# A change to a kernel

A Trainium2 kernel in raw Bass. Each change is traced through the code before it is run; then its result is given, and at the end why.

## The inputs

From the reference program:

~~~python
D_MODEL = 1024
BATCH = 1
SEQ = 512
DEPTH = 2
N_MIXERS = 3
N_A = len(range(0, DEPTH, N_MIXERS))
N_B = len(range(1, DEPTH, N_MIXERS))
N_C = len(range(2, DEPTH, N_MIXERS))
N_SUBLAYERS = 3
N_MOD = 3
CONV_WIDTH = 31
N_HEADS = 16
HEAD_DIM = D_MODEL // N_HEADS
Q_BLOCK = 128
POOL_WINDOWS = (2, 4, 8, 16)
POOL_GROUPS = len(POOL_WINDOWS)
POOL_GROUP_DIM = D_MODEL // POOL_GROUPS
D_FF = ((8 * D_MODEL // 3 + 127) // 128) * 128
EPS = 1e-6
kernel_name = "hybrid_conv_stickbreak_pool_macaron"
_drawn_inputs = setup_inputs
def setup_inputs(seed: int = 0) -> dict:
    key = jax.random.key(seed)
    ks = jax.random.split(key, 26)
    n = lambda k, shape, s: jax.random.normal(k, shape, jnp.float32) * s
    D, F, G = D_MODEL, D_FF, POOL_GROUP_DIM
    return {
        "x": n(ks[0], (BATCH, SEQ, D), 1.0),
        "c": n(ks[1], (BATCH, D), 1.0),
        "cond_w": n(ks[2], (D, D), D ** -0.5),
        "cond_b": n(ks[3], (D,), 0.02),
        "ada_w": n(ks[4], (DEPTH, D, N_SUBLAYERS * N_MOD * D), 0.1 * D ** -0.5),
        "ada_b": n(ks[5], (DEPTH, N_SUBLAYERS * N_MOD * D), 0.02),
        "norm_g": 1.0 + n(ks[6], (DEPTH, N_SUBLAYERS, D), 0.02),
        "ffn_w1": n(ks[7], (DEPTH, 2, D, F), D ** -0.5),
        "ffn_w3": n(ks[8], (DEPTH, 2, D, F), D ** -0.5),
        "ffn_w2": n(ks[9], (DEPTH, 2, F, D), F ** -0.5),
        "a_w_in": n(ks[10], (N_A, D, 2 * D), D ** -0.5),
        "a_b_in": n(ks[11], (N_A, 2 * D), 0.02),
        "a_dw": n(ks[12], (N_A, CONV_WIDTH, D), CONV_WIDTH ** -0.5),
        "a_dw_b": n(ks[13], (N_A, D), 0.02),
        "a_ln_g": 1.0 + n(ks[14], (N_A, D), 0.02),
        "a_ln_b": n(ks[15], (N_A, D), 0.02),
        "a_w_out": n(ks[16], (N_A, D, D), D ** -0.5),
        "a_b_out": n(ks[17], (N_A, D), 0.02),
        "b_w_qkv": n(ks[18], (N_B, D, 3 * D), D ** -0.5),
        "b_q_g": 1.0 + n(ks[19], (N_B, HEAD_DIM), 0.02),
        "b_k_g": 1.0 + n(ks[20], (N_B, HEAD_DIM), 0.02),
        "b_w_o": n(ks[21], (N_B, D, D), D ** -0.5),
        "p_w": n(ks[22], (N_C, POOL_GROUPS, G, G), G ** -0.5),
        "p_b": n(ks[23], (N_C, POOL_GROUPS, G), 0.02),
        "p_scale": 1.0 + n(ks[24], (N_C, D), 0.1),
    }
def setup_inputs(seed=0):
    import zlib
    import numpy as np
    out = dict(_drawn_inputs(seed))
    spreads = {}
    factors = {'cond_b': 8.0,
     'a_b_in': 4.394,
     'a_ln_g': 4.194,
     'a_ln_b': 4.71,
     'a_b_out': 2.816,
     'b_q_g': 8.0,
     'b_k_g': 22.63}
    for name, (base, spread) in spreads.items():
        noise = np.random.default_rng([zlib.crc32(name.encode()), seed]).standard_normal(out[name].shape)
        drawn = base * np.exp(spread * noise) if base else spread * noise
        out[name] = __import__('jax').numpy.asarray(drawn.astype(out[name].dtype))
    for name, factor in factors.items():
        out[name] = (out[name] * factor).astype(out[name].dtype)
    return out
~~~

## The kernel

This version passes the check below. Parts that the changes do not touch are left out, as marked.

~~~python
from contextlib import ExitStack
import numpy as np
import concourse.bass as bass
from concourse import mybir
F32 = mybir.dt.float32
F32R = mybir.dt.float32r
ALU = mybir.AluOpType
ACT = mybir.ActivationFunctionType
P = 128
S = 512
D = 1024
F = 2816
KD = D // P
# ... lines 14 to 23 stand in the diff
EXP_LN_SET = 6
NEG = -1.0e30
SLAB = KD * 2 * P
DOWN = HF * P
GW = 512
NFFN = 4
PIECE = [slice(512, 1280), slice(0, 512)]
QL = S + (S - P) + P + (S - 2 * P)
N_UP = [0, 50, 88, 142]
N_DOWN = [n + KF for n in N_UP]
N_CONV = N_DOWN[0] + 2 * KD
N_OUT = N_CONV + KD
N_QKV = N_DOWN[2] + 2 * KD
N_WO = N_QKV + 12
assert N_UP[1] == N_OUT + 4 and N_UP[2] == N_DOWN[1] + 2 * KD and N_UP[3] == N_WO + 4
# ... lines 39 to 51 left out
def trunk(nc, x_in, up_in, down_in, mix_in, ada_in, vec_in, dw_in, dwb_in, con_in, ind_in, sel_in, out):
    ctx = ExitStack()
    with ctx:
        def sb(name, shape, dt=F32):
            return ctx.enter_context(nc.sbuf_tensor(name, shape, dt))
        def sem(name):
            return ctx.enter_context(nc.semaphore(name))
# ... lines 59 to 62 left out
        with nc.sbuf_tensor("sq_tmp", [P, 2, S], F32) as sq_tmp:
            pass
        parts = sb("parts", [P, 2, S], F32R)
        ss = sb("ss", [P, S])
        ada_acc = sb("ada_acc", [P, GW])
        acc_hi, acc_lo = parts[:, 0, :], parts[:, 1, :]
        fac_hi, fac_lo = parts[:, 0, :], parts[:, 1, :]
        ident = sb("ident", [P, P])
        ones = sb("ones", [P, P])
        ones_r = sb("ones_r", [P, P], F32R)
        st_r = sb("st_r", [P, 4], F32R)
        vec = sb("vec", [P, NVEC])
        mods = sb("mods", [P, 2 * 9 * KD])
        e_pre = sb("e_pre", [P, KD])
        e_col = sb("e_col", [P, KD])
# ... lines 78 to 84 stand in the diff
        raw = [raw0, None]
        wsp = [w0, None]
        with ExitStack() as scope:
            def ov(name, shape, dt=F32):
                return scope.enter_context(nc.sbuf_tensor(name, shape, dt))
# ... lines 90 to 92 left out
            g_hi = ov("g_hi", [P, KF, S], F32R)
            g_lo = ov("g_lo", [P, KF, S], F32R)
# ... lines 95 to 97 left out
        with ExitStack() as scope:
# ... lines 99 to 102 left out
            v_sum = ov("v_sum", [P, S])
            prod = ov("prod", [P, KD, S])
            u_blk = ov("u_blk", [P, 2, 4, S + PBM - 1])
# ... lines 106 to 109 left out
        with ExitStack() as scope:
# ... lines 111 to 120 left out
            v_lo = ov("v_lo", [P, 4, D], F32R)
            con = ov("con", [P, 4, P], F32R)
        with ExitStack() as scope:
            ov("pad_d", [P, 3 * SLAB])
            sel = ov("sel", [32, KD, P], F32R)
            y = ov("y", [32, 4, S])
            y_hi = ov("y_hi", [32, S], F32R)
            y_lo = ov("y_lo", [32, S], F32R)
            sel_f = ov("sel_f", [32, KD, P])
            con_f = ov("con_f", [P, 4, P])
            ind = ov("ind", [P, KD, 32])
        ps = ctx.enter_context(nc.psum_tensor("ps", [P, 8, S], F32))
        pair = [[ps[:, 0, :], ps[:, 1, :]], [ps[:, 2, :], ps[:, 3, :]]]
        down_ps = [ps[:, 4, :], ps[:, 5, :]]
# ... lines 135 to 140 stand in the diff
        stage_s = [sem(f"stage_in{i}") for i in range(6)]
        raw_s = [sem("raw0_in"), sem("raw1_in")]
        ada_s = sem("ada_in")
        dw_s = sem("dw_in")
        con_s = sem("con_in")
# ... lines 146 to 149 left out
        slab_done = sem("slab_done")
        half_done = sem("half_done")
        ada_step = sem("ada_step")
        start_pe = sem("start_pe")
        acch_done = sem("acch_done")
        accl_done = sem("accl_done")
        ada_sum = sem("ada_sum")
        mod_done = sem("mod_done")
# ... lines 158 to 164 stand in the diff
        fac_step = sem("fac_step")
        facr_step = sem("facr_step")
        gs_done = sem("gs_done")
        gate_done = sem("gate_done")
# ... lines 169 to 181 left out
        u_done = sem("u_done")
        ublk_s = [sem(f"ublk_in{i}") for i in range(2)]
# ... lines 184 to 190 left out
        tapp_done = sem("tapp_done")
        v_done = sem("v_done")
        pad_done = sem("pad_done")
        vsum_step = sem("vsum_step")
        mean_done = sem("mean_done")
        vc_done = sem("vc_done")
# ... lines 197 to 226 left out
        def mod(layer, sub, which, i=0, n=KD):
            at = ((layer * 3 + sub) * 3 + which) * KD + i
            return mods[:, at:at + n]
        def f32(ap):
            return ap.bitcast(F32)
        def z_of(t, p):
            base = 3 * S * (t % 2)
# ... lines 234 to 245 stand in the diff
        def _(sp):
            def load(n, src, cols=SLAB):
                if n >= 2:
                    sp.wait_ge(lo_done, n - 1)
                sp.dma_start(raw[n % 2][:, 0:cols], src).then_inc(raw_s[n % 2], 16)
            def load_ada(a):
                sp.wait_ge(ada_step, 4 * a + (STEP0 - 48))
                sp.dma_start(ada_raw[:, :, :].rearrange("p k n -> p (k n)"), ada_in[a, :, :]).then_inc(ada_s, 16)
            def up_loads(j, i, ada):
                for s in range(2):
                    sp.wait_ge(lo_done, N_UP[j] + 2 * i + s + 1)
                    sp.dma_start(raw[s][:, :], up_in[KF * j + 2 * i + 2 + s, :, :]).then_inc(raw_s[s], 16)
                    if ada:
                        load_ada(2 * (Q_FFN[j] + i) + s)
            def ffn_loads(j):
# ... lines 261 to 271 left out
                for lo_i, hi_i in ((1, 7), (7, KD)) if j == 0 else ((1, KD),):
                    with sp.Fori(lo_i, hi_i) as i:
                        for s in range(2):
                            sp.wait_ge(lo_done, N_DOWN[j] + 2 * i - 1 + s)
# ... lines 276 to 279 left out
            sp.dma_start(vec[:, :], vec_in).then_inc(vec_s, 16)
            sp.dma_start(ident[:, :], con_in[:, 0, :]).then_inc(vec_s, 16)
            for a in range(12):
                g = a // 2 - 3
                if a >= 6:
                    sp.wait_ge(ada_step, sum(START_ROWS[:g]) + (START_ROWS[g] if a % 2 else 4))
                if a >= 6 and a % 2:
                    sp.wait_ge(start_pe, g + 1)
                sp.dma_start(stage[a % 6][:, :, :].rearrange("p k n -> p (k n)"), ada_in[a, :, :]) \
                    .then_inc(stage_s[a % 6], 16)
                if a == 5:
                    for i in range(2):
                        sp.dma_start(x[:, 4 * i:4 * i + 4, :], x_in[:, 4 * i:4 * i + 4, :]).then_inc(x_in_s[i], 16)
# ... lines 293 to 308 stand in the diff
            sp.dma_start(dw[:, :, :], dw_in).then_inc(dw_s, 16)
# ... lines 310 to 316 stand in the diff
                load(N_UP[1] + s, up_in[KF + s, :, :])
            ffn_loads(1)
            for s in range(2):
                load(N_UP[2] + s, up_in[2 * KF + s, :, :])
            ffn_loads(2)
            for s in range(12):
                load(N_QKV + s, mix_in[12 + s, :, :])
                if s == 1:
                    sp.wait_ge(x_done, 4 * KD)
                    sp.dma_start(con_f[:, :, :], con_in).then_inc(con_s, 16)
                    sp.dma_start(ind[:, :, :], ind_in).then_inc(con_s, 16)
                    sp.dma_start(sel_f[:, :, :], sel_in).then_inc(con_s, 16)
            load(N_WO, mix_in[24, :, :])
            sp.wait_ge(cum_done, 2 * HEADS)
# ... lines 331 to 335 left out
            for d in range(KD):
                sp.wait_ge(x_done, 5 * KD + d + 1)
                sp.dma_start(out[:, d, :], x[:, d, :]).then_inc(out_s, 16)
            sp.wait_ge(out_s, 16 * KD)
        @block.gpsimd
        def _(pool):
            pool.memset(eps_col, EPS).then_inc(ones_done, 1)
            pool.memset(ones[:, :], 1.0).then_inc(ones_done, 1)
            def squares(m, c):
                if c == 0 or c == KD - 1:
                    return
                pool.wait_ge(sq_done, KD * m + c + 1)
                if c > 1:
                    pool.wait_ge(ss_step, ss_steps(m) + c - 1)
                a = sq_tmp[:, 0, :] if c == 1 else ss[:, :]
                pool.tensor_tensor(ss[:, :], a, sq_tmp[:, c % 2, :], ALU.add).then_inc(ss_step, 1)
            def h_odds(m):
                for c in range(1, KD, 2):
                    pool.wait_ge(hhi_done, KD * m + c + 1)
                    pool.tensor_tensor(h_lo[:, c, :], t_buf(c), f32(h_hi[:, c, :]), ALU.subtract) \
                        .then_inc(h_odd_done, 1)
            def acc_lows(j, n):
                with pool.Fori(0, n) as i:
                    pool.wait_ge(acch_done, i + (N_SPLIT[j] + 1))
                    pool.tensor_tensor(acc_lo, ada_acc[:, :], f32(acc_hi), ALU.subtract).then_inc(accl_done, 1)
# ... lines 361 to 364 left out
            for c in range(KD):
                squares(1, c)
            h_odds(1)
            def v_add(c):
# ... lines 369 to 374 stand in the diff
            pool.wait_ge(dw_s, 32)
            def tap_matrices(c):
                if c >= 2:
                    pool.wait_ge(tapp_done, c - 1)
                n = 4 * PB[c]
                pool.tensor_tensor(
                    taps_w[:, c % 2, 0:n * 32].rearrange("p (t m) -> p t m", t=n),
# ... lines 382 to 399 stand in the diff
                h_odds(m)
                if m < 5:
                    acc_lows(m - 2, min(Q_BODIES[m - 2], 10))
            def sp_low(t):
# ... lines 404 to 406 left out
                pool.tensor_tensor(sp_lo[:, PIECE[0]], sp_abs[:, t % 2, PIECE[0]], f32(sp_hi[:, PIECE[0]]),
                                   ALU.subtract).then_inc(splo_b_done, 1)
            def a_low(t):
# ... lines 410 to 412 left out
                pool.tensor_tensor(a_lo[:, :], a_f[:, :], f32(a_hi[:, :]), ALU.subtract).then_inc(alo_done, 1)
# ... lines 414 to 422 left out
        def _(act):
            def hi(n, cols=SLAB):
                act.wait_ge(raw_s[n % 2], 16 * (n // 2 + 1))
                if n >= 2:
                    act.wait_ge(slab_done, n - 1)
# ... lines 428 to 436 stand in the diff
            def table():
# ... lines 438 to 443 stand in the diff
            def h_his(m, layer, sub):
                for c in range(KD):
                    act.wait_ge(t_done, KD * m + c + 1)
                    shift = mod(layer, sub, 0, c, 1)
# ... lines 448 to 453 left out
            def up_step(j, i, s, split=True, ada=False):
# ... lines 455 to 458 left out
                act.wait_ge(slab_done, n + 1)
                act.activation(act_tmp[:, s, :], pair[s][0], ACT.Silu).then_inc(silu_done, 1)
# ... lines 461 to 465 left out
            def ffn(j, m, nxt, last=False):
# ... lines 467 to 482 left out
                for d in range(KD):
# ... lines 484 to 488 left out
                    if not last:
                        square(m, d, x[:, d, :], x_done, KD * max(0, m - 2) + d + 1)
                if not last:
                    hi(nxt + 1)
            act.wait_ge(ones_done, 2)
            act.activation(st[:, 21:22], ones[:, 0:1], ACT.Silu)
            act.wait_ge(mod_done, 2)
            act.activation(e_col[:, :], e_pre[:, :], ACT.Silu).then_inc(e_done, 1)
            for c in range(KD):
                square(0, c, x[:, c, :], x_in_s[c // 4], 16)
            table()
            root(0)
            hi(N_UP[0])
            hi(N_UP[0] + 1)
            h_his(0, 0, 0)
# ... lines 504 to 515 stand in the diff
                if c >= 1:
# ... lines 517 to 526 stand in the diff
                act.activation(t_buf(c), t_buf(c), ACT.Silu, scale=vcol("ln_g", c),
                               bias=vcol("ln_b", c)).then_inc(yact_done, 1)
                act.wait_ge(yact_done, c + 1)
                act.activation(h_hi[:, c, :], t_buf(c), ACT.Copy).then_inc(hhi_done, 1)
            def out_steps(n0, m, nxt):
                for i in range(4):
                    if i < 2:
                        hi(n0 + i + 2)
                    elif i == 2:
                        hi(nxt)
                    for d in (2 * i, 2 * i + 1):
                        square(m, d, x[:, d, :], x_done, KD * (m - 2) + d + 1)
                hi(nxt + 1)
# ... lines 540 to 549 left out
            def y_root(g):
                act.wait_ge(yv_done, g + 1)
                act.activation(y[:, 1, :], y[:, 0, :], ACT.Sqrt).then_inc(ysq_done, 1)
            for s in range(12):
                if s < 11:
                    hi(N_QKV + s + 2)
                if s < 8:
                    for c in (2 * s, 2 * s + 1):
# ... lines 558 to 560 left out
                        act.activation(sq_tmp[:, c % 2, :], qk[:, c, :], ACT.Square).then_inc(qksq_done, 1)
                else:
                    act.wait_ge(slab_done, N_QKV + s + 1)
# ... lines 564 to 571 left out
            def o_high(t):
                act.wait_ge(av_done, t + 1)
                q = slice(HD * (t % 2), HD * (t % 2) + HD)
                act.activation(h_hi[q, t // 2, :], ps[q, 6 + t % 2, :], ACT.Copy).then_inc(ohi_done, 1)
# ... lines 576 to 584 left out
            for t in range(HEADS):
                if t == 0:
                    act.wait_ge(bc_done, 2 * KD)
                for p in range(2):
# ... lines 589 to 596 left out
                    act.activation(w, w, ACT.Ln, bias=ones[:, 0:1]).then_inc(ln_step, 1)
# ... lines 598 to 611 left out
        def _(dve):
            def lo(n, cols=SLAB):
                dve.wait_ge(hi_done, n + 1)
                dve.tensor_tensor(wsp[n % 2][:, 1, 0:cols], raw[n % 2][:, 0:cols], f32(wsp[n % 2][:, 0, 0:cols]), ALU.subtract) \
                    .then_inc(lo_done, 1)
            def ada_half(q, s, buf, acc, rows=4):
                for k in range(rows):
# ... lines 619 to 621 left out
                    if s == 0 and k == 0:
                        dve.tensor_scalar(acc, buf[:, k, :], w, None, ALU.mult).then_inc(ada_step, 1)
                    else:
                        dve.wait_ge(ada_step, a)
                        dve.scalar_tensor_tensor(out=acc, in0=buf[:, k, :], scalar=w, in1=acc, op0=ALU.mult,
                                                 op1=ALU.add).then_inc(ada_step, 1)
            def ada_take(q):
                dve.wait_ge(ada_sum, q + 1)
                if isinstance(q, int) and q < 2:
                    dst, b = e_pre[:, 4 * q:4 * q + 4], vcol("cond_b", 4 * q, 4)
                else:
# ... lines 633 to 642 stand in the diff
                dve.wait_ge(vec_step, 4 * m + 3)
                dve.scalar_tensor_tensor(out=y1, in0=y1, scalar=-0.5, in1=vv, op0=ALU.mult, op1=ALU.mult) \
                    .then_inc(vec_step, 1)
                dve.wait_ge(vec_step, 4 * m + 4)
                dve.scalar_tensor_tensor(out=sd, in0=y1, scalar=1.5, in1=y0, op0=ALU.add, op1=ALU.mult) \
# ... lines 648 to 650 left out
                for part in range(2):
                    if part == 1:
                        dve.tensor_tensor(y0, sd, f32(st_r[:, :]), ALU.subtract).then_inc(facr_step, 1)
                    dve.wait_ge(facr_step, 2 * m + part + 1)
                    dve.tensor_tensor(
# ... lines 656 to 658 left out
                        ALU.mult).then_inc(rdiag_done, 1)
            def h_lows(m, layer, sub):
                dve.wait_ge(mod_done, 2 + 18 * layer + 6 * sub + 4)
                dve.scalar_tensor_tensor(out=gs[:, :], in0=mod(layer, sub, 1), scalar=1.0,
                                         in1=vcol("norm_g", (3 * layer + sub) * KD, KD), op0=ALU.add,
                                         op1=ALU.mult).then_inc(gs_done, 1)
# ... lines 665 to 668 left out
                for c in range(0, KD, 2):
                    for b in (c, c + 1):
# ... lines 671 to 674 left out
                        dve.scalar_tensor_tensor(out=t_buf(b), in0=x[:, b, :], scalar=gs[:, b:b + 1],
                                                 in1=row, op0=ALU.mult, op1=ALU.mult).then_inc(t_done, 1)
# ... lines 677 to 680 left out
            def gate(layer, sub, k, factor_):
                dve.wait_ge(mod_done, 2 + 18 * layer + 6 * sub + 6)
                dve.tensor_scalar(gt[:, :], mod(layer, sub, 2), 1.0, factor_, ALU.add, ALU.mult).then_inc(gate_done, 1)
                dve.wait_ge(gate_done, k)
            def x_add(d, src):
                dve.scalar_tensor_tensor(out=x[:, d, :], in0=src, scalar=gt[:, d:d + 1], in1=x[:, d, :],
                                         op0=ALU.mult, op1=ALU.add).then_inc(x_done, 1)
            def up_step(j, i, s, ada, split=True, take=True):
# ... lines 689 to 691 left out
                dve.tensor_tensor(act_tmp[:, s, :], act_tmp[:, s, :], pair[s][1], ALU.mult).then_inc(g_full, 1)
# ... lines 693 to 742 left out
            dve.tensor_copy(ones_r[:, :], ones[:, :]).then_inc(ones_done, 1)
# ... lines 744 to 766 left out
            for b in range(2):
                last = dve.memset(u[:, b, 0:W - 1], 0.0)
                last.then_inc(pad_done, 1)
# ... lines 770 to 774 left out
            def taps(c, lo_t, hi_t):
                for t in range(lo_t, hi_t):
                    src = u[:, c % 2, t:t + S]
                    w = dw[:, c, t:t + 1]
                    dst = v[:, c, :] if t % 2 == 0 else v_odd[:, :]
                    if t == 0:
                        dve.tensor_scalar(dst, src, w, vcol("dw_b", c), ALU.mult, ALU.add).then_inc(tap_step, 1)
                    elif t >= 2:
                        if t == 3:
                            dve.wait_ge(tap_one, c + 1)
                        else:
                            dve.wait_ge(tap_step, tap_steps(c, max(2, t - 1)))
                        dve.scalar_tensor_tensor(out=dst, in0=src, scalar=w, in1=dst, op0=ALU.mult, op1=ALU.add) \
                            .then_inc(tap_step, 1)
            def combine(c):
# ... lines 790 to 795 stand in the diff
                    dve.wait_ge(ublk_s[c % 2], 256 * (c // 2))
                    dve.wait_ge(tap_one, c - 1)
                dve.scalar_tensor_tensor(out=u[:, c % 2, W - 1:], in0=pair[c % 2][0], scalar=vcol("b_in", c),
                                         in1=act_tmp[:, c % 2, :], op0=ALU.add, op1=ALU.mult).then_inc(u_done, 1)
                dve.wait_ge(u_done, c + 1)
# ... lines 801 to 836 stand in the diff
                    dve.tensor_tensor(h_lo[:, b, :], t_buf(b), f32(h_hi[:, b, :]), ALU.subtract) \
                        .then_inc(h_done, 1)
            gate(0, 1, 2, 1.0)
            dve.tensor_tensor(gb[:, :], gt[:, :], vcol("b_out", 0, KD), ALU.mult).then_inc(gb_done, 1)
            dve.wait_ge(gb_done, 1)
            for d in range(KD):
                dve.tensor_scalar(x[:, d, :], x[:, d, :], gb[:, d:d + 1], None, ALU.add).then_inc(bo_step, 1)
            dve.wait_ge(bo_step, KD)
            for i in range(4):
                if i < 2:
                    lo(N_OUT + i + 2)
                elif i == 2:
                    lo(N_UP[1])
                for b in range(2):
                    if b == 0 and i >= 1:
                        dve.wait_ge(half_done, i)
                    else:
                        dve.wait_ge(slab_done, N_OUT + i + 1)
# ... lines 855 to 866 left out
            def head_factors(g):
                dve.wait_ge(ind_done, KD * (g + 1))
                dve.tensor_scalar(y[:, 0, :], ps[0:32, 6 + g, :], 1.0 / HD, EPS, ALU.mult, ALU.add).then_inc(yv_done, 1)
# ... lines 870 to 872 left out
                dve.tensor_tensor(y[:, 3, :], y[:, 2, :], y[:, 2, :], ALU.mult).then_inc(yn_step, 1)
                dve.wait_ge(yn_step, 4 * g + 2)
                dve.scalar_tensor_tensor(out=y[:, 3, :], in0=y[:, 3, :], scalar=-0.5, in1=y[:, 0, :], op0=ALU.mult,
                                         op1=ALU.mult).then_inc(yn_step, 1)
                dve.wait_ge(yn_step, 4 * g + 3)
                dve.scalar_tensor_tensor(out=y[:, 3, :], in0=y[:, 3, :], scalar=1.5, in1=y[:, 2, :], op0=ALU.add,
                                         op1=ALU.mult).then_inc(yn_step, 1)
# ... lines 880 to 884 left out
                dve.tensor_tensor(y_lo[:, :], y[:, 3, :], f32(y_hi[:, :]), ALU.subtract).then_inc(y_done, 1)
# ... lines 886 to 889 left out
            for s in range(12):
# ... lines 891 to 895 left out
                else:
                    for b in range(2):
                        dve.wait_ge(vhi_done, 2 * (s - 8) + b + 1)
                        at = (slice(None), slice(2 * b, 2 * b + 2), slice(256 * (s - 8), 256 * (s - 7)))
# ... lines 900 to 965 left out
            for i in range(4):
                if i < 2:
                    lo(N_WO + i + 2)
                elif i == 2:
                    lo(N_UP[3])
                for b in range(2):
                    if b == 0 and i >= 1:
                        dve.wait_ge(half_done, 3 + i)
                    else:
                        dve.wait_ge(slab_done, N_WO + i + 1)
                    x_add(2 * i + b, pair[i % 2][b])
            h_lows(6, 1, 2)
            lo(N_UP[3] + 1)
            ffn(3, 6, 1, 2, None, last=True)
        @block.tensor
        def _(pe):
            def triple(dst, a_hi_, a_lo_, b_hi_, b_lo_, start, stop):
# ... lines 983 to 992 stand in the diff
                        for b in range(2):
                            last = triple(banks[b], w[:, 0, at[b]], w[:, 1, at[b]], h_hi[:, k, :], h_lo[:, k, :],
                                          k == 0, k == KD - 1)
                        continue
                    pe.wait_ge(hhi_done, KD * m + k + 1)
                    for b in range(2):
                        for part in range(2):
                            pe.matmul(banks[b], w[:, part, at[b]], h_hi[:, k, :], start=(k == 0 and part == 0),
                                      stop=False, skip_group_check=True)
                    if m == 2 or k % 2 == 0:
                        pe.wait_ge(h_done, h_parts(m) + (k if m == 2 else k // 2) + 1)
                    else:
                        pe.wait_ge(h_odd_done, h_odd_parts(m) + k // 2 + 1)
                    for b in range(2):
                        last = pe.matmul(banks[b], w[:, 0, at[b]], h_lo[:, k, :], start=False, stop=(k == KD - 1),
                                         skip_group_check=True)
                return last
            def two_chunks_in_turn(slot, banks):
                w = wsp[slot]
                for b in range(2):
                    for k in range(KD):
                        at = slice((2 * k + b) * P, (2 * k + b + 1) * P)
                        last = triple(banks[b], w[:, 0, at], w[:, 1, at], h_hi[:, k, :], h_lo[:, k, :],
                                      k == 0, k == KD - 1)
                    last.then_inc((half_done, slab_done)[b], 1)
            def stats(m):
                sums(m)
                spread(m)
            def sums(m):
# ... lines 1022 to 1038 stand in the diff
                pe.wait_ge(rdiag_done, 2 * m + 2)
                pe.matmul(row, ones_r[:, :], fac_lo, start=False, stop=True).then_inc(row_done, 1)
            def ada_reduce(q, acc):
                pe.wait_ge(ada_step, 8 * q + (STEP0 - 40))
                for c in range(4):
                    last = pe.matmul(ada_ps[:, 2 * c:2 * c + 1], acc[:, c * P:(c + 1) * P], ones[:, 0:1], start=True, stop=True)
                last.then_inc(ada_sum, 1)
            def ada_reduce_split(n):
                pe.wait_ge(accl_done, n)
                for c in range(4):
                    at = slice(c * P, (c + 1) * P)
                    pe.matmul(ada_ps[:, 2 * c:2 * c + 2], acc_hi[:, at], ones_r[:, 0:2], start=True, stop=False)
                    last = pe.matmul(ada_ps[:, 2 * c:2 * c + 2], acc_lo[:, at], ones_r[:, 0:2], start=False, stop=True)
                last.then_inc(ada_sum, 1)
            def start_group(q, between=None):
# ... lines 1054 to 1059 left out
                for c in range(4):
                    for k in range(START_ROWS[q] - 4, 4):
                        b = e_col[:, 4 + k:5 + k] if q >= 2 else vcol("c", 4 + k)
                        last = pe.matmul(ada_ps[:, 2 * c:2 * c + 1], w[:, k, c * P:(c + 1) * P], b,
                                         start=(c == 0 and k == START_ROWS[q] - 4), stop=False, skip_group_check=True)
                last.then_inc(start_pe, 1)
# ... lines 1066 to 1068 left out
                for c in range(4):
                    last = pe.matmul(ada_ps[:, 2 * c:2 * c + 1], act_tmp[:, q % 2, c * P:(c + 1) * P], ones[:, 0:1],
                                     start=False, stop=True, skip_group_check=True)
                last.then_inc(ada_sum, 1)
            def up_step(j, i, s, m, ada):
                pe.wait_ge(lo_done, N_UP[j] + 2 * i + s + 1)
                reduce_ = (lambda: ada_reduce_split(N_SPLIT[j] + i)) if ada and s == 1 else None
                two_chunks(s, pair[s], m, reduce_).then_inc(slab_done, 1)
            def ffn(j, m):
# ... lines 1078 to 1088 left out
                with pe.Fori(0, KD // 2) as i:
                    for s in range(2):
                        for half in range(2):
# ... lines 1092 to 1094 left out
                            for k in range(HF):
                                at = slice(k * P, (k + 1) * P)
                                f = HF * half + k
                                last = triple(down_ps[s], w[:, 0, at], w[:, 1, at], g_hi[:, f, :], g_lo[:, f, :],
                                              f == 0, f == KF - 1)
                            last.then_inc(slab_done, 1)
# ... lines 1101 to 1109 left out
            start_group(4)
            start_group(5, lambda: spread(0))
            ffn(0, 0)
            stats(1)
            def conv_in(c):
# ... lines 1115 to 1121 stand in the diff
                if c >= 2:
                    pe.wait_ge(v_done, c - 1)
                for t in range(PB[c]):
                    for g in range(4):
                        at = (g * PB[c] + t) * 32
                        last = pe.matmul(ps[32 * g:32 * g + 32, 4 + c % 2, :], taps_w[:, c % 2, at:at + 32],
                                         u_blk[:, c % 2, g, t:t + S], start=(t == 0), stop=(t == PB[c] - 1),
                                         skip_group_check=True)
                last.then_inc(tapp_done, 1)
            for c in range(KD):
# ... lines 1132 to 1143 stand in the diff
                    pe.wait_ge(x_done, KD + 2 * (i - 1))
                if i == 0:
                    two_chunks(0, pair[0], 2).then_inc(slab_done, 1)
                else:
                    two_chunks_in_turn(i % 2, pair[i % 2])
            stats(3)
            ffn(1, 3)
            stats(4)
            ffn(2, 4)
            stats(5)
            def head_sums(c):
                pe.wait_ge(con_s, 48)
                pe.wait_ge(qksq_done, c + 1)
                pe.matmul(ps[0:32, 6 + c // KD, :], ind[:, c % KD, :], sq_tmp[:, c % 2, :], start=(c % KD == 0),
# ... lines 1158 to 1165 left out
            for s in range(12):
                n = N_QKV + s
                pe.wait_ge(lo_done, n + 1)
                if s < 8:
                    two_chunks(s % 2, pair[s % 2], 5 if s == 0 else None).then_inc(slab_done, 1)
                else:
                    w = wsp[s % 2]
                    for c in range(4):
                        dst = pair[s % 2][c // 2][:, 256 * (c % 2):256 * (c % 2) + 256]
                        for k in range(KD):
                            at = slice(2 * P * k, 2 * P * (k + 1))
                            cols = slice(P * c, P * (c + 1))
                            last = triple(dst, h_hi[:, k, cols], h_lo[:, k, cols], w[:, 0, at], w[:, 1, at],
                                          k == 0, k == KD - 1)
                    last.then_inc(slab_done, 1)
# ... lines 1181 to 1189 left out
            def logits(t):
# ... lines 1191 to 1199 left out
                for p, blocks in enumerate(((1, 3, 2), (0,))):
# ... lines 1201 to 1205 left out
                    for c in blocks:
                        keys = slice(P * c, P * (c + 1))
                        seen = slice(P * c, S)
                        last = triple(zps[:, span(base, c, P * c)], qk_s[rows, c2 % 2, 2, keys],
# ... lines 1210 to 1212 left out
            def suffix(t):
                base = 3 * S * (t % 2)
                for p, blocks in enumerate(((1, 2, 3), (0,))):
                    for part in (sp_hi, sp_lo):
# ... lines 1217 to 1220 left out
                        for c in blocks:
                            for later in range(c, 4):
                                last = pe.matmul(zps[:, span(base, c, P * later)],
# ... lines 1224 to 1227 left out
            def values(t):
# ... lines 1229 to 1234 left out
                for c in range(4):
                    last = triple(ps[:, 6 + t % 2, P * c:S], v_hi[:, c, cols], v_lo[:, c, cols],
# ... lines 1237 to 1249 left out
            for k in range(KD):
# ... lines 1251 to 1253 left out
                for b in range(2):
                    at = slice((2 * k + b) * P, (2 * k + b + 1) * P)
                    last = triple(pair[0][b], wsp[0][:, 0, at], wsp[0][:, 1, at], h_hi[:, k, :], h_lo[:, k, :],
# ... lines 1257 to 1311 left out
~~~

## The check

Each version is built for the chip and then run in the instruction-level simulator with its race detector on. The run must end, and the outputs must be finite and agree with the reference within bounds. A version can fail by a data race, a semaphore race, a deadlock, NaN or inf, wrong values, a read of memory that it has not written, or a refusal by the build. The simulator fills memory that was never written with NaN and refuses most reads of bytes that still belong to an earlier tile.

## Change 1, to the kernel above

~~~diff
--- before.py
+++ after.py
@@ -14,10 +14,12 @@
 KF = F // P
 HF = KF // 2
 W = 31
-PB = [3] * 6 + [4, 7]
+PB = [5] * KD
 TV = [W - 4 * b for b in PB]
 PB_AT = [4 * sum(PB[:c]) for c in range(KD)]
 PBM = max(PB)
+PIVOT = 4
+CENTRED = {5: (0, 1, 2), 6: (3, 4, 5), 7: (6,)}
 HEADS = 16
 HD = D // HEADS
 EPS = 1e-6
@@ -78,7 +80,7 @@
         gs = sb("gs", [P, KD])
         gb = sb("gb", [P, KD])
         gt = sb("gt", [P, KD])
-        st = sb("st", [P, 24])
+        st = sb("st", [P, 32])
         eps_col = st[:, 22:23]
         raw0 = sb("raw0", [P, SLAB])
         w0 = sb("w0", [P, 2, SLAB], F32R)
@@ -135,6 +137,10 @@
         row = ps[:, 6, :]
         ada_ps = ps[:, 7, 0:8]
         mean_row = ps[:, 7, :]
+        pivot_row = ps[:, 6, :]
+        ln_sq, ln_sum = ps[:, 4, 0:4], ps[:, 0, 0:4]
+        pivot_ps = ps[:, 7, 0:4]
+        pivot_col, off_sq = st[:, 24:28], st[:, 28:32]
         zps = ps[:, :, :].rearrange("p b s -> p (b s)")
         x_in_s = [sem(f"x_in{i}") for i in range(2)]
         vec_s = sem("vec_in")
@@ -158,7 +164,11 @@
         e_done = sem("e_done")
         sq_done = sem("sq_done")
         ss_step = sem("ss_step")
-        lns_step = sem("lns_step")
+        pivot_done = sem("pivot_done")
+        pivot_kept = sem("pivot_kept")
+        cen_done = sem("cen_done")
+        lnsum_done = sem("lnsum_done")
+        off_step = sem("off_step")
         stat_done = sem("stat_done")
         vec_step = sem("vec_step")
         sqrt_done = sem("sqrt_done")
@@ -234,12 +244,22 @@
             return zps[:, base + PIECE[p].start:base + PIECE[p].stop]
         def spread_bank(b):
             return down_ps[b % 2] if b < KD or b >= 14 else ps[:, 6 + b % 2, :]
+        def restack(queue, c, groups):
+            queue.wait_ge(u_done, c + 1)
+            if c >= 2:
+                queue.wait_ge(tapp_done, c - 1)
+            n = S + PB[c] - 1
+            for g in groups:
+                for j in range(4):
+                    at = TV[c] + PB[c] * j
+                    queue.dma_start(u_blk[32 * j:32 * j + 32, c % 2, g, 0:n],
+                                    u[32 * g:32 * g + 32, c % 2, at:at + n]).then_inc(ublk_s[c % 2], 16)
         def h_parts(m):
             return 4 * m + (4 if m > 2 else 0)
         def h_odd_parts(m):
             return 4 * m - (4 if m > 2 else 0)
         def ss_steps(m):
-            return 6 * m - (3 if m > 2 else 0)
+            return 6 * m
         def t_buf(c):
             return (sq_tmp if c % 4 >= 2 else act_tmp)[:, c % 2, :]
         @block.sync
@@ -293,16 +313,6 @@
             for s in range(2):
                 load(N_UP[0] + s, up_in[s, :, :])
             ffn_loads(0)
-            def restack(c):
-                sp.wait_ge(u_done, c + 1)
-                if c >= 2:
-                    sp.wait_ge(tapp_done, c - 1)
-                n = S + PB[c] - 1
-                for g in range(4):
-                    for j in range(4):
-                        at = TV[c] + PB[c] * j
-                        sp.dma_start(u_blk[32 * j:32 * j + 32, c % 2, g, 0:n],
-                                     u[32 * g:32 * g + 32, c % 2, at:at + n]).then_inc(ublk_s[c % 2], 16)
             for c in range(2):
                 load(N_CONV + c, mix_in[c, :, :])
             sp.wait_ge(x_done, KD)
@@ -310,7 +320,7 @@
             sp.dma_start(dw_blk[:, :], dwb_in).then_inc(dw_s, 16)
             for c in range(KD):
                 load(N_CONV + c + 2, mix_in[c + 2, :, :])
-                restack(c)
+                restack(sp, c, (0, 1))
             for i in range(2, 4):
                 load(N_OUT + i, mix_in[8 + i, :, :])
             for s in range(2):
@@ -369,6 +379,8 @@
                 pool.wait_ge(v_done, c + 1)
                 if c > 1:
                     pool.wait_ge(vsum_step, c - 1)
+                if c == PIVOT:
+                    pool.wait_ge(pivot_done, 1)
                 a = v[:, 0, :] if c == 1 else v_sum[:, :]
                 pool.tensor_tensor(v_sum[:, :], a, v[:, c, :], ALU.add).then_inc(vsum_step, 1)
             pool.wait_ge(eye_done, 4)
@@ -382,18 +394,22 @@
                     eye_blk[:, :].rearrange("p (t m) -> p t m", t=1).broadcast_to((P, n, 32)),
                     dw_blk[:, PB_AT[c]:PB_AT[c] + n].rearrange("p (t m) -> p t m", m=1).broadcast_to((P, n, 32)),
                     ALU.mult).then_inc(tapw_done, 1)
+            def distance_add(c):
+                pool.wait_ge(sq_done, KD * 2 + c + 1)
+                if c > 1:
+                    pool.wait_ge(ss_step, ss_steps(2) + c - 1)
+                a = prod[:, 0, :] if c == 1 else ss[:, :]
+                pool.tensor_tensor(ss[:, :], a, prod[:, c, :], ALU.add).then_inc(ss_step, 1)
             tap_matrices(0)
             for c in range(KD):
                 if c + 1 < KD:
                     tap_matrices(c + 1)
                 if c >= 2:
                     v_add(c - 1)
-            for c in range(1, 4):
-                pool.wait_ge(sq_done, KD * 2 + c + 1)
-                if c > 1:
-                    pool.wait_ge(ss_step, ss_steps(2) + c - 1)
-                a = prod[:, 0, :] if c == 1 else ss[:, :]
-                pool.tensor_tensor(ss[:, :], a, prod[:, c, :], ALU.add).then_inc(ss_step, 1)
+                for b in CENTRED.get(c - 1, ()):
+                    if b >= 1:
+                        distance_add(b)
+            distance_add(KD - 2)
             for m in range(3, 6):
                 for c in range(KD):
                     squares(m, c)
@@ -428,9 +444,6 @@
                 act.activation(wsp[n % 2][:, 0, 0:cols], raw[n % 2][:, 0:cols], ACT.Copy).then_inc(hi_done, 1)
             def square(m, c, src, ready, value):
                 act.wait_ge(ready, value)
-                if m == 2:
-                    act.activation(prod[:, c, :], src, ACT.Square).then_inc(sq_done, 1)
-                    return
                 if c >= 2:
                     act.wait_ge(ss_step, ss_steps(m) + max(1, c - 2))
                 act.activation(sq_tmp[:, c % 2, :], src, ACT.Square).then_inc(sq_done, 1)
@@ -438,6 +451,10 @@
                 act.wait_ge(ones_done, 2)
                 act.activation(st[:, 20:21], ones[:, 0:1], ACT.Sqrt)
             def root(m):
+                if m == 2:
+                    act.wait_ge(vec_step, 4 * m + 1)
+                    act.activation(st[:, 4:8], st[:, 0:4], ACT.Sqrt).then_inc(sqrt_done, 1)
+                    return
                 act.wait_ge(stat_done, m + 1)
                 act.activation(st[:, 4:8], row[:, 0:4], ACT.Sqrt, bias=eps_col, scale=1.0 / D) \
                     .then_inc(sqrt_done, 1)
@@ -504,12 +521,13 @@
             ffn(0, 1, N_CONV)
             root(1)
             h_his(1, 0, 1)
+            def distance(c):
+                act.wait_ge(cen_done, c + 1)
+                act.activation(prod[:, c, :], prod[:, c, :], ACT.Square).then_inc(sq_done, 1)
             for c in range(KD):
                 act.wait_ge(slab_done, N_CONV + c + 1)
                 act.activation(act_tmp[:, c % 2, :], pair[c % 2][1], ACT.Sigmoid, bias=vcol("b_in", KD + c)) \
                     .then_inc(sig_done, 1)
-                if c < KD - 1:
-                    hi(N_CONV + c + 2)
                 if c == 0:
                     act.wait_ge(dw_s, 32)
                     act.wait_ge(pad_done, 3)
@@ -517,10 +535,13 @@
                     act.wait_ge(vodd_done, c)
                 act.wait_ge(u_done, c + 1)
                 act.activation(v_odd[:, :], u[:, c % 2, 1:1 + S], ACT.Copy, scale=dw[:, c, 1:2]).then_inc(tap_one, 1)
-            hi(N_OUT + 1)
-            for c in range(KD):
-                square(2, c, v[:, c, :], vc_done, c + 1)
+                restack(act, c, (2, 3))
+                hi(N_CONV + c + 2)
+                for b in CENTRED.get(c - 1, ()):
+                    distance(b)
+            distance(KD - 2)
             table()
+            distance(KD - 1)
             root(2)
             for c in range(KD):
                 act.wait_ge(t_done, KD * 2 + c + 1)
@@ -633,10 +654,21 @@
                     dst = mods[:, :].rearrange("p (g n) -> p g n", n=4)[:, q - 2, :]
                     b = vcol("ada_b", 0, 144).rearrange("p (g n) -> p g n", n=4)[:, q - 2, :]
                 dve.tensor_tensor(dst, ada_ps.rearrange("p (n b) -> p n b", b=2)[:, :, 0], b, ALU.add).then_inc(mod_done, 1)
+            def centre(c):
+                dve.scalar_tensor_tensor(out=v[:, c, :], in0=mean_row, scalar=-1.0 / D, in1=v[:, c, :], op0=ALU.mult,
+                                         op1=ALU.add).then_inc(vc_done, 1)
             def factor(m):
                 vv, sd, y0, y1 = st[:, 0:4], st[:, 4:8], st[:, 8:12], st[:, 16:20]
-                dve.wait_ge(sqrt_done, m + 1)
-                dve.tensor_scalar(vv, row[:, 0:4], 1.0 / D, EPS, ALU.mult, ALU.add).then_inc(vec_step, 1)
+                if m == 2:
+                    dve.wait_ge(stat_done, m + 1)
+                    dve.wait_ge(off_step, 3)
+                    dve.scalar_tensor_tensor(out=vv, in0=ln_sq, scalar=1.0 / D, in1=off_sq, op0=ALU.mult,
+                                             op1=ALU.subtract).then_inc(vec_step, 1)
+                    centre(2)
+                    dve.wait_ge(sqrt_done, m + 1)
+                else:
+                    dve.wait_ge(sqrt_done, m + 1)
+                    dve.tensor_scalar(vv, row[:, 0:4], 1.0 / D, EPS, ALU.mult, ALU.add).then_inc(vec_step, 1)
                 dve.reciprocal(y0, sd).then_inc(vec_step, 1)
                 dve.wait_ge(vec_step, 4 * m + 2)
                 dve.tensor_tensor(y1, y0, y0, ALU.mult).then_inc(vec_step, 1)
@@ -790,6 +822,11 @@
                 dve.wait_ge(tapp_done, c + 1)
                 dve.wait_ge(vodd_done, c + 1)
                 dve.tensor_tensor(v[:, c, :], v[:, c, :], down_ps[c % 2], ALU.add).then_inc(v_done, 1)
+            def from_pivot(c):
+                dve.wait_ge(pivot_done, 1)
+                dve.wait_ge(v_done, c + 1)
+                dve.scalar_tensor_tensor(out=prod[:, c, :], in0=pivot_row, scalar=-1.0 / (PIVOT * P), in1=v[:, c, :],
+                                         op0=ALU.mult, op1=ALU.add).then_inc(cen_done, 1)
             for c in range(KD):
                 dve.wait_ge(sig_done, c + 1)
                 if c >= 2:
@@ -801,36 +838,45 @@
                 taps(c, 0, 1)
                 if c < KD - 1:
                     lo(N_CONV + c + 2)
-                taps(c, 1, min(TV[c], 13))
-                if 1 <= c < KD - 1:
+                taps(c, 1, 5)
+                if c >= 1:
                     combine(c - 1)
-                taps(c, min(TV[c], 13), TV[c])
+                if c == 5:
+                    dve.wait_ge(pivot_done, 1)
+                    dve.tensor_copy(pivot_col, pivot_ps).then_inc(pivot_kept, 1)
+                for b in CENTRED.get(c, ()):
+                    from_pivot(b)
+                taps(c, 5, TV[c])
                 dve.wait_ge(tap_step, tap_steps(c, TV[c]))
                 dve.wait_ge(tap_one, c + 1)
                 dve.tensor_tensor(v[:, c, :], v[:, c, :], v_odd[:, :], ALU.add).then_inc(vodd_done, 1)
-            combine(KD - 2)
+            lo(N_OUT + 1)
             combine(KD - 1)
+            from_pivot(KD - 1)
             dve.wait_ge(mean_done, 1)
-            for c in range(KD):
-                dve.scalar_tensor_tensor(out=v[:, c, :], in0=mean_row, scalar=-1.0 / D, in1=v[:, c, :], op0=ALU.mult,
-                                         op1=ALU.add).then_inc(vc_done, 1)
-            dve.wait_ge(sq_done, KD * 2 + 6)
-            dve.tensor_tensor(prod[:, 4, :], prod[:, 4, :], prod[:, 5, :], ALU.add).then_inc(lns_step, 1)
-            dve.wait_ge(sq_done, KD * 2 + 8)
-            dve.tensor_tensor(prod[:, 6, :], prod[:, 6, :], prod[:, 7, :], ALU.add).then_inc(lns_step, 1)
-            dve.wait_ge(lns_step, 2)
-            dve.tensor_tensor(prod[:, 4, :], prod[:, 4, :], prod[:, 6, :], ALU.add).then_inc(lns_step, 1)
-            dve.wait_ge(lns_step, 3)
-            dve.wait_ge(ss_step, ss_steps(2) + 3)
-            dve.tensor_tensor(prod[:, 4, :], prod[:, 4, :], ss[:, :], ALU.add).then_inc(lns_step, 1)
-            lo(N_OUT + 1)
+            centre(0)
+            centre(1)
+            dve.wait_ge(lnsum_done, 1)
+            dve.wait_ge(pivot_kept, 1)
+            dve.scalar_tensor_tensor(out=off_sq, in0=pivot_col, scalar=-D / (PIVOT * P), in1=ln_sum, op0=ALU.mult,
+                                     op1=ALU.add).then_inc(off_step, 1)
+            dve.wait_ge(off_step, 1)
+            dve.scalar_tensor_tensor(out=off_sq, in0=off_sq, scalar=1.0 / D ** 2, in1=off_sq, op0=ALU.mult,
+                                     op1=ALU.mult).then_inc(off_step, 1)
+            dve.wait_ge(off_step, 2)
+            dve.tensor_scalar(off_sq, off_sq, EPS, None, ALU.subtract).then_inc(off_step, 1)
             factor(2)
+            centre(3)
+            centre(4)
             dve.wait_ge(row_done, 3)
             for c in range(KD + 1):
                 if c < KD:
                     if c >= 4:
                         dve.wait_ge(h_done, h_parts(2) + c - 3)
+                    dve.wait_ge(vc_done, c + 1)
                     dve.tensor_tensor(t_buf(c), v[:, c, :], row, ALU.mult).then_inc(t_done, 1)
+                if c + 5 < KD:
+                    centre(c + 5)
                 if c >= 1:
                     b = c - 1
                     dve.wait_ge(hhi_done, KD * 2 + b + 1)
@@ -983,10 +1029,10 @@
                 pe.matmul(dst, a_hi_, b_hi_, start=start, stop=False, skip_group_check=True)
                 pe.matmul(dst, a_hi_, b_lo_, start=False, stop=False, skip_group_check=True)
                 return pe.matmul(dst, a_lo_, b_hi_, start=False, stop=stop, skip_group_check=True)
-            def two_chunks(slot, banks, m=None, between=None):
+            def two_chunks(slot, banks, m=None, between=None, at_k=2):
                 w = wsp[slot]
                 for k in range(KD):
-                    if k == 2 and between:
+                    if k == at_k and between:
                         between()
                     at = [slice((2 * k + b) * P, (2 * k + b + 1) * P) for b in range(2)]
                     if m is None:
@@ -1022,17 +1068,13 @@
                 def add(src, first, sem_):
                     for c in range(4):
                         last = pe.matmul(row[:, c:c + 1], src[:, c * P:(c + 1) * P], ones[:, 0:1],
-                                         start=(first and c == 0), stop=(not first or m == 2), skip_group_check=True)
+                                         start=(first and c == 0), stop=not first, skip_group_check=True)
                     if sem_ is not None:
                         last.then_inc(sem_, 1)
-                if m == 2:
-                    pe.wait_ge(lns_step, 4)
-                    add(prod[:, 4, :], True, stat_done)
-                else:
-                    pe.wait_ge(ss_step, ss_steps(m) + 6)
-                    add(ss, True, None)
-                    pe.wait_ge(sq_done, KD * m + KD)
-                    add(sq_tmp[:, 1, :], False, stat_done)
+                pe.wait_ge(ss_step, ss_steps(m) + 6)
+                add(ss, True, None)
+                pe.wait_ge(sq_done, KD * m + KD)
+                add(sq_tmp[:, 1, :], False, stat_done)
             def spread(m):
                 pe.wait_ge(rdiag_done, 2 * m + 1)
                 pe.matmul(row, ones_r[:, :], fac_hi, start=True, stop=False)
@@ -1115,7 +1157,17 @@
                 pe.wait_ge(lo_done, N_CONV + c + 1)
                 if c >= 2:
                     pe.wait_ge(u_done, c - 1)
-                two_chunks(c % 2, pair[c % 2], 1 if c == 0 else None).then_inc(slab_done, 1)
+                two_chunks(c % 2, pair[c % 2], 1 if c == 0 else None, pivot if c == PIVOT + 1 else None, 4) \
+                    .then_inc(slab_done, 1)
+            def token_sums(dst, src, start, stop):
+                for b in range(4):
+                    last = pe.matmul(dst[:, b:b + 1], src[:, b * P:(b + 1) * P], ones[:, 0:1],
+                                     start=(start and b == 0), stop=stop, skip_group_check=True)
+                return last
+            def pivot():
+                pe.wait_ge(vsum_step, PIVOT - 1)
+                pe.matmul(pivot_row, ones[:, :], v_sum[:, :], start=True, stop=True)
+                token_sums(pivot_ps, v_sum, True, True).then_inc(pivot_done, 1)
             def conv_taps(c):
                 pe.wait_ge(tapw_done, c + 1)
                 pe.wait_ge(ublk_s[c % 2], 256 * (c // 2 + 1))
@@ -1132,12 +1184,19 @@
                 conv_in(c)
                 if c >= 1:
                     conv_taps(c - 1)
+            pe.wait_ge(vsum_step, KD - 2)
+            pe.wait_ge(pivot_kept, 1)
+            pe.matmul(mean_row, ones[:, :], v_sum[:, :], start=True, stop=False)
+            token_sums(ln_sum, v_sum, True, False)
             conv_taps(KD - 1)
-            pe.wait_ge(vsum_step, KD - 2)
-            pe.matmul(mean_row, ones[:, :], v_sum[:, :], start=True, stop=False)
+            pe.wait_ge(ss_step, ss_steps(2) + 6)
+            token_sums(ln_sq, ss, True, False)
             pe.wait_ge(v_done, KD)
             pe.matmul(mean_row, ones[:, :], v[:, KD - 1, :], start=False, stop=True).then_inc(mean_done, 1)
-            stats(2)
+            token_sums(ln_sum, v[:, KD - 1, :], False, True).then_inc(lnsum_done, 1)
+            pe.wait_ge(sq_done, KD * 2 + KD)
+            token_sums(ln_sq, prod[:, KD - 1, :], False, True).then_inc(stat_done, 1)
+            spread(2)
             for i in range(4):
                 pe.wait_ge(lo_done, N_OUT + i + 1)
                 if i >= 2:
~~~

### Trace

1. The hunks in order.
 - Constants: `PB = [5] * KD`, so TV=11, PBM=5 and PB_AT=20c. PIVOT and CENTRED are new.
 - `st` grows to 32 columns.
 - New PSUM names: pivot_row (bank 6), ln_sq (bank 4, columns 0:4), ln_sum (bank 0, 0:4), pivot_ps (bank 7, 0:4).
 - Five semaphores are added and lns_step is dropped.
 - `restack` is shared by SP (groups 0,1) and ACT (groups 2,3). `ss_steps` becomes 6m.
 - Pool: a pivot wait in v_add, and distance_add(1..6) partly inside the loop.
 - ACT: m==2 leaves square, root(2) reads st, `hi` moves after restack, distance(c) squares prod.
 - DVE: centre, from_pivot, the new factor(2), the moved combine.
 - PE: between/at_k, token_sums, pivot, ln sums.

2. Tap geometry. With TV=11, `at` is 11, 16, 21, 26 and n = 512+4 = 516, so the last read ends at 542 = S+W-1. conv_taps reads t:t+S with t≤4, ending at 516, all of it written. u_blk shrinks by two columns per row. The shapes of dw_blk and taps_w and the host packing are left out; an already uneven PB with `PB_AT` has to be handled there.

3. Can the split restack break `ublk_s`? SP issues 2·4 DMAs and ACT 2·4, 16 increments each: 256 per chunk, matching `256 * (c // 2 + 1)`. SP and ACT increment one semaphore, but each wait needs the full sum. restack(c) on either queue waits `tapp_done` ≥ c-1, which proves conv_taps(c-2) met its own wait. It also waits `u_done` ≥ c+1, which DVE gives only after its `256*(c//2)` wait. So no increment for c can fill the count for c-2. The Trainium skill warns about two in-flight DMAs sharing a semaphore with partial counts; here only totals are waited on. That closes it.

4. Does the moved `hi` deadlock? At DVE c=4, `lo(N_CONV+6)` needs ACT's hi(N_CONV+6), after ACT's restack(4). ACT needs vodd_done 4 (DVE trip 3), u_done 5 (given before lo), and tapp_done 3, that is conv_taps(2), which PE runs before conv_in(4). The raw slab needs SP's load, gated by lo_done N_CONV+5 from DVE trip 2. slab_done N_CONV+5 is conv_in(4), already done for sig_done. No cycle. At c=0 and c=1 restack waits only u_done. At c=7, hi(N_CONV+9)=hi(N_OUT+1): its load follows lo(N_CONV+7) of DVE trip 5, and lo(N_OUT+1) follows the loop. The hi sequence has no gap or duplicate.

5. Pivot cycle? PE inside conv_in(5) at k=4 waits `vsum_step` ≥ 3, that is v_add(3) on Pool trip 4. That trip first runs tap_matrices(5), waiting tapp_done 4 (conv_taps(3), ahead of conv_in(5) on PE). v_add(3) wants v_done 4, from combine(3) in DVE trip 4, which needs only conv_in(4), conv_taps(3) and tap_one 4. v_add(4) waits `pivot_done`, so v_sum is not overwritten while PE reads it. Pool trip 5's tap_matrices(6) waits conv_taps(4), behind conv_in(5), and that matmul needs tap matrices from Pool trip 3. Closed.

6. End of the conv loop. DVE from_pivot: trip 5 does 0,1,2 after combine(4); trip 6 does 3,4,5 after combine(5); trip 7 does 6 after combine(6); then 7. cen_done rises in chunk order. ACT distance: trip 6 does 0..2, trip 7 does 3..5, then 6, table, 7. Pool: trip 6 adds 1,2; trip 7 adds 3,4,5; then 6. That gives six ss_step increments: 12 to 18.
 PE waits vsum_step 6 before conv_taps(7). v_add(6) sits behind Pool's adds 1,2, which need ACT trip 6 and cen_done 3: no need of conv_taps(7). combine(7) needs conv_taps(7), which needs ublk from ACT trip 7's restack (tapp_done 6). PE then waits ss_step 18, from distance(6), cen_done 7, DVE trip 7. No loop.

7. Final chain. PE sends mean_done and lnsum_done after v_done 8, then waits sq_done 24: distance(7), after from_pivot(7), which DVE issues before waiting mean_done. stat_done becomes 3. DVE computes vv (vec_step 9); ACT's `vec_step ≥ 4*m+1` = 9 releases the root; DVE runs centre(2), then waits sqrt_done 3. reciprocal makes 10, matching `4*m+2`; four steps per m are kept.

8. PSUM banks.
 - Bank 6: pivot_row is read up to from_pivot(7); spread(2) rewrites it after rdiag_done, later on DVE.
 - Bank 7: pivot_ps is copied before `pivot_kept`, which PE waits on before mean_row. `centre` reads mean_row to chunk 7 while PE writes bank 6, a different bank.
 - Bank 0: the last reader of pair[0][0] is DVE's u for c=6, before combine(6), v_add(6) and vsum_step 6. The next writer, the output projection, waits hhi_done after DVE has read ln_sum.
 - Bank 4: combine(6) is its last reader, ordered by the same vsum_step 6; conv_taps(7) is in bank 5.
 No two engines meet.

9. has_written. `start` on b==0 clears the bank's bits and columns 1..3 then overwrite. The Trainium skill's PSUM page gives that behaviour: bits clear over the whole bank for the written quadrants, and a matmul without the flag overwrites where clear. Nothing starts a group in banks 0, 4 or 7 between the two halves of ln_sum, ln_sq or mean_row. The second halves accumulate.

10. Arithmetic. p = (sum of v0..v3)/512. off = ln_sum − 2·pivot_col = D(mean−p). off·off/D² − EPS is subtracted from ln_sq/D, giving var+EPS. ss holds squares 0..6 (prod[0] is the first operand) and prod[7] is added: all eight. v_sum holds 0..6 plus v[7]: all eight. Cancellation is only of (mean−p)², mild. Each tensor operation has one PSUM input at most. off_sq steps are each waited for.

11. SBUF hazards. centre writes v[c] after mean_done; Pool's reads ended at vsum_step 6. PE's second read of v[7] for ln_sum ends at lnsum_done, before centre(2) and centre(7). prod is now written in DVE trip 5; it overlays FFN buffers whose PE reads ended before DVE's x updates. Pool's ss write for m=2 follows stats(1), through tapp_done. m=3 squares wait 18+, matching ss_steps(3). centre(5..7) are issued at c=0..2, ahead of their vc_done waits. st[24:32] is fresh and written before being read.

12. Neighbours. `table()` before distance(7) leaves Square running beside Sqrt; the skill lists cheap filler functions in every set and a load is placed where needed. The removed lns_step waits went with their only printed users.

13. Forecast: no fault met. The riskiest access is ln_sum in bank 0, closed by `pe.wait_ge(vsum_step, KD - 2)` before and DVE's read ahead of factor(2) after. Residual doubt lies in the left-out shapes and in one DMA semaphore fed from two queues. The version should pass.

Verdict before the run: it passes the check (chance of passing: 82 in 100).

### Result

The version passed the check. It also gave the right result on a Trainium2 chip.

## Why change 1 passed

A near version failed with a data race:

~~~text
PsumBankConflict: PSUM bank conflict (core 0): DVE READ(ps) and the earlier PE WRITE(ps) both use PSUM bank 4, partitions 0-31, and nothing orders them: the earlier instruction is PE instruction #2327 and engine DVE is only synchronized with PE instructions through #2323.
Prior Instruction I-5700 :  PE Matmult out=[dt.float32@ps_set+2051:[[4096, 128], [1, 1]]] in=[dt.float32@ones_set:[[128, 128], [1, 1]], dt.float32@prod_set+3968:[[4096, 128], [1, 128]]] start_tensor_calc=False stop_tensor_calc=True tile_size=(128, 128) tile_position=(0, 0)  update:S[stat_done]++1
[cut]
~~~

From that version to this one:

~~~diff
--- before.py
+++ after.py
@@ -139,5 +139,5 @@
         mean_row = ps[:, 7, :]
         pivot_row = ps[:, 6, :]
-        ln_sq, ln_sum = ps[:, 4, 0:4], ps[:, 4, 4:8]
+        ln_sq, ln_sum = ps[:, 4, 0:4], ps[:, 0, 0:4]
         pivot_ps = ps[:, 7, 0:4]
         pivot_col, off_sq = st[:, 24:28], st[:, 28:32]
@@ -1191,5 +1191,5 @@
             conv_taps(KD - 1)
             pe.wait_ge(ss_step, ss_steps(2) + 6)
-            token_sums(ln_sq, ss, False, False)
+            token_sums(ln_sq, ss, True, False)
             pe.wait_ge(v_done, KD)
             pe.matmul(mean_row, ones[:, :], v[:, KD - 1, :], start=False, stop=True).then_inc(mean_done, 1)
~~~

The easiest place to break is the pair of token sums that DVE reads in `factor(2)` and just before it. DVE reads `ln_sum` after `dve.wait_ge(lnsum_done, 1)`, yet PE goes on to the closing `ln_sq` matmuls, which signal only `stat_done`. The line that keeps this right is `ln_sq, ln_sum = ps[:, 4, 0:4], ps[:, 0, 0:4]`: the sum that is read early lies in bank 0, while PE still writes bank 4. `ln_sq` itself is read only after `dve.wait_ge(stat_done, m + 1)`.

In the near version both sums were in bank 4 at disjoint columns. Its message names the PE write from `prod`, with `update:S[stat_done]++1`, and a DVE read of bank 4 that knows PE only through #2323, four instructions earlier. The four matmuls of that token sum fit this, so the read is likely the `off_sq` step on `ln_sum`, ordered by `lnsum_done` alone. The Trainium skill's PSUM page gives the rule: two engines may not touch one bank and quadrant together, whatever the columns. With the banks apart, `ln_sq` must open its own group, hence `token_sums(ln_sq, ss, True, False)` in place of `False`.

The trace in hindsight. The forecast was right. Step 8 decided it, with step 7 for the order: bank 0 holds `ln_sum`, bank 4 `ln_sq`. Step 8 closes the entry and exit of bank 0, but never says that PE writes bank 4 while DVE may read bank 0, which is the risk the near version met.

Step 8 is false in "`centre` reads mean_row to chunk 7 while PE writes bank 6, a different bank": `dve.wait_ge(row_done, 3)` comes before the loop that issues centre(5) to centre(7), so only the earlier centres can overlap `spread(2)`; the banks do differ. Step 5 is false in "which needs only conv_in(4), conv_taps(3) and tap_one 4": ahead of combine(3), DVE's trip 4 also runs `lo(N_CONV + c + 2)`, which waits for ACT's hi(N_CONV+6), and `taps(c, 1, 5)`, whose t == 3 waits for tap_one 5. Both come from ACT's trip 4, which does not wait for the pivot, so the step's conclusion stands.

The pass settles step 13's doubts for the check: the left-out shapes, and `ublk_s` fed from two queues. Steps 2, 11 and 12 leaned partly on left-out or unprinted matter: host packing, overlays, table loads.

To carry over. When a change places several small PSUM sums that another engine reads at different times, check for each read that every matmul still due in that bank, not just in those columns, is either covered by the semaphore the read waits on or held by a PE wait until the read is done, as `pivot_kept` does; and check that each bank's first sum has `start`.
